# A change to a kernel

A Trainium2 kernel in raw Bass. Each change is traced through the code before it is run; then its result is given, and at the end why.

## The inputs

From the reference program:

~~~python
D_MODEL = 1024
BATCH = 1
SEQ = 512
DEPTH = 2
D_NSA = 512
D_LRU = 512
D_CONV = 512
D_MIX = D_NSA + D_LRU + D_CONV
HEAD_DIM = 64
N_HEADS = D_NSA // HEAD_DIM
N_KV = 2
N_REP = N_HEADS // N_KV
KV_W = N_KV * HEAD_DIM
L_CMP = 32
S_CMP = 16
CMP_HIDDEN = 256
L_SLC = 64
K_SEL = 16
WINDOW = 512
Q_BLOCK = 128
N_BRANCH = 3
ROPE_THETA = 10000.0
LRU_BLOCKS = 8
LRU_BLOCK_W = D_LRU // LRU_BLOCKS
LRU_CONV = 4
LRU_C = 8.0
CONV_K = 31
EPS = 1e-6
NEG = -1e30
FORCE = 1e4
COL_SIZES = (D_NSA, KV_W, KV_W, KV_W, KV_W, KV_W, KV_W, N_HEADS * N_BRANCH,
             D_NSA, D_LRU, D_LRU, D_CONV, D_CONV, D_CONV)
N_IN = D_NSA * 2 + KV_W * 6 + N_HEADS * N_BRANCH + D_LRU * 2 + D_CONV * 3
GRID_W = 64
MEM_LEN = 256
NEG_2 = -1e30
A_HEADS = 8
A_KV_HEADS = 2
B_HEADS = 8
B_KV_HEADS = 2
B_WINDOW = 128
C_HEADS = 8
C_Q_RANK = 256
C_KV_RANK = 128
C_NOPE = 64
C_ROPE = 32
C_V = 64
D_HEADS = 8
D_WIN_R = 8
D_WIN_C = 16
X_HEADS = 4
X_HEAD_DIM = 128
IN_AB = sum(AB_SIZES)
def setup_inputs(seed=0):
    out = dict(first_inputs(seed))
    for name, value in second_inputs(seed + 1).items():
        if name != "x":
            out[name + "_2"] = value
    return out
def setup_inputs(seed=0):
    import zlib
    import numpy as np
    out = dict(_drawn_inputs(seed))
    spreads = {}
    factors = {'norm_g': 3.485,
     'b_gate': 8.0,
     'cmp_pos': 8.0,
     'lru_b_a': 8.0,
     'lru_b_i': 8.0,
     'conv_dw_b': 3.587,
     'conv_ln_g': 6.511,
     'conv_ln_b': 7.163,
     'g_mix_2': 3.475,
     'g_qa_2': 8.0,
     'g_ka_2': 8.0,
     'sink_b_2': 64.0,
     'g_cq_2': 8.0,
     'g_ckv_2': 8.0,
     'rpb_d_2': 6.407,
     'g_xq_2': 7.287,
     'g_mem_2': 4.42}
    for name, (base, spread) in spreads.items():
        noise = np.random.default_rng([zlib.crc32(name.encode()), seed]).standard_normal(out[name].shape)
        drawn = base * np.exp(spread * noise) if base else spread * noise
        out[name] = __import__('jax').numpy.asarray(drawn.astype(out[name].dtype))
    for name, factor in factors.items():
        out[name] = (out[name] * factor).astype(out[name].dtype)
    return out
~~~

## The kernel

This version passes the check below. Parts that the changes do not touch are left out, as marked.

~~~python
from contextlib import ExitStack
import numpy as np
import concourse.bass as bass
from concourse import mybir
F32 = mybir.dt.float32
F32R = mybir.dt.float32r
I32 = mybir.dt.int32
ALU = mybir.AluOpType
ACT = mybir.ActivationFunctionType
AX = mybir.AxisListType
P = 128
T = 512
NT = T // P
D = 1024
DC = D // P
# ... lines 16 to 37 left out
LN_TILES = 44
# ... lines 39 to 42 left out
SCORES = (1, 2, 3)
# ... lines 44 to 50 left out
class Strip:
    def __init__(self, part, kind, idx, weight, layer, col, chunks, operand, width=P, cols=T, twice=False, stat=None):
        self.part, self.kind, self.idx, self.weight, self.layer = part, kind, idx, weight, layer
# ... lines 54 to 57 left out
        if kind in HEAD_KINDS:
            first = col - P * idx + HD * idx
            self.columns = np.concatenate([np.arange(first, first + HD), np.arange(first + 4 * HD, first + 5 * HD)])
class Piece:
    def __init__(self, at, k, m, w, strip):
        self.at, self.k, self.m, self.w, self.strip = at, k, m, w, strip
        self.whole = strip.whole
        self.pool = not self.whole and not (strip.part[0] in ("XK", "XV") and k)
def plan():
    strips = []
    def add(*a, **k):
        strips.append(Strip(*a, **k))
    for l in range(LAYERS):
# ... lines 71 to 83 left out
        for c in range(4):
            add(("PW", l), "pw2", c, "conv_w_pw2", l, P * c, 4, ("un", l))
        for c in range(DC):
            add(("OUT", l), "resid", c, "w_out", l, P * c, 12, ("mix", l), stat=("h1", l + 1) if l + 1 < LAYERS else ("h2", 0))
# ... lines 88 to 126 left out
    at, pieces = 0, []
    for n, s in enumerate(strips):
# ... lines 129 to 135 left out
    return strips, pieces, at
def part_range(strips, part):
    ns = [s.n for s in strips if s.part == part]
    return range(ns[0], ns[-1] + 1)
# ... lines 140 to 164 left out
def build(nc, stream, x_in, mem_in, pos_in, par_in, const_in, extra_in, lruw_in, bias_in, out, counts):
    STRIPS, PIECES, _ = plan()
    new = {}
    first_pass = counts is None
    with ExitStack() as ctx:
# ... lines 170 to 183 left out
        def after(topic, key=None):
            if key is None:
                return sem(topic), new[topic]["#"]
            if first_pass:
                return sem(topic), 1
            return sem(topic), counts[topic][key]
# ... lines 190 to 193 left out
        op_hi = sb("op_hi", [P, DC, T], F32R)
        op_lo = sb("op_lo", [P, DC, T], F32R)
        side_hi = sb("side_hi", [P, 11, T], F32R)
        side_lo = sb("side_lo", [P, 11, T], F32R)
# ... lines 198 to 211 left out
        PAD = CONV_K - 1
        CONV_W = 4 * (PAD + T)
        conv_area = sb("conv_area", [P, CONV_W + 5 * T])
        u_conv = conv_area[:, 0:CONV_W].rearrange("p (c t) -> p c t", c=4)
        acc = conv_area[:, CONV_W:CONV_W + 4 * T].rearrange("p (c t) -> p c t", c=4)
        TEMP = 11 * T
        temp = sb("temp", [P, TEMP])
# ... lines 219 to 225 stand in the diff
            return consts[:, a:a + w]
        def PR(name, l=0, i=0, w=1):
            a, _ = PARAM_AT[(name, l)]
            return par[:, a + i:a + i + w]
        ident = C("ident")
        def operand(name, k):
            kind = name[0]
            if kind in ("h1", "h2", "h3", "h4", "mix2"):
                return op_hi[:, k, :], op_lo[:, k, :]
            if kind == "mix":
                return (op_hi[:, k, :], op_lo[:, k, :]) if k < 4 else (side_hi[:, k - 4, :], side_lo[:, k - 4, :])
            if kind == "un":
                return op_hi[:, 4 + k, :], op_lo[:, 4 + k, :]
            if kind == "mix3":
                return op_hi[:, 4 + k, :], op_lo[:, 4 + k, :]
            if kind == "cq":
                return side_hi[:, 8 + k, :], side_lo[:, 8 + k, :]
            if kind == "ckv":
                return side_hi[:, 10, :], side_lo[:, 10, :]
            if kind == "act":
                return side_hi[:, k, :], side_lo[:, k, :]
            if kind == "mem":
                a, b = 7 + k // 2, MEM * (k % 2)
                return side_hi[:, a, b:b + MEM], side_lo[:, a, b:b + MEM]
# ... lines 250 to 252 left out
        kc_hi, kc_lo = (t[:, 8, 0:2 * CMP_PAD].rearrange("p (g n) -> p g n", g=2) for t in (side_hi, side_lo))
        def vz_of(v):
            return vz[:, v, :, :] if v < 4 else vz2[:, v - 4, :, :]
        def latent(h):
            return (op_hi, op_lo, h) if h < 4 else (side_hi, side_lo, h - 4)
        def tiles(part):
# ... lines 259 to 262 left out
            if kind == "NSA":
                for j in range(4):
                    for i, br in [(None, 0)] + [(i, br) for i in range(NT) for br in (1, 2)]:
                        for r in range(2):
# ... lines 267 to 269 left out
                            if br == 0:
                                qs = [slice(P * b, P * b + P) for b in range(NT)]
                                t.update(q=[qk(side_hi, side_lo, j, rows, q) for q in qs], k=(kc_hi[rows, r, :], kc_lo[rows, r, :]),
                                         nk=NT * CMP_PAD, mask=C("cmp_mask"), pos=r, gate=gates[:, :, 3 * h], cmp=True,
                                         pv=[(vcz[:, b, r, :], q) for b, q in enumerate(qs)])
                            else:
                                qs, nk = slice(P * i, P * i + P), P * (i + 1)
                                t.update(q=qk(side_hi, side_lo, j, rows, qs), k=qk(side_hi, side_lo, 3 + br, rows, slice(0, nk)),
# ... lines 278 to 283 left out
            elif kind in ("A2", "B2", "C2", "D2"):
                for j in range(4):
                    for i in range(NT):
                        for r in range(2):
# ... lines 288 to 291 left out
                            if kind in ("A2", "B2"):
                                first = 0 if kind == "A2" else 5
                                q = qk(side_hi, side_lo, first + j, rows, qs)
# ... lines 295 to 307 left out
                            else:
                                q = qk(side_hi, side_lo, j, rows, qs)
                                v, kchunk, yc = h, 4 + j, 4 + j
                                mask = bias_t[:, h % 4, 7 - 2 * i:15 - 2 * i, :].rearrange("p a b -> p (a b)")
                            k = qk(side_hi, side_lo, kchunk, rows, ks) if kind != "C2" else qk(hi, lo, 4 + c, rows, ks)
# ... lines 313 to 316 left out
            else:
                for pair in range(2):
                    for i in range(NT):
                        for r in range(2):
                            h = 2 * pair + r
                            qs = slice(P * i, P * i + P)
                            q = qk(side_hi, side_lo, h, slice(0, P), qs)
                            k = qk(side_hi, side_lo, 4 + pair, slice(0, P), slice(MEM * r, MEM * r + MEM))
# ... lines 325 to 376 left out
                return [(extra("rotc"), "krope")]
            return []
        UNITS = []
        for s in sorted(STRIPS, key=lambda s: (s.n + 3, 1) if s.kind in ("qn", "kn") else (s.n + 1, 0)):
            s.units = []
            for u in rope_units(s):
                s.units.append(len(UNITS))
                UNITS.append(u)
# ... lines 385 to 391 stand in the diff
        for l in range(LAYERS):
            if l == 0:
                PROGRAM += [("norm", ("h2", l), "g_mix", l), ("tables2", "1d"), ("strips", ("AB", 0)), ("end",), ("mem", l),
                            ("attend", ("AB2", 0))]
            else:
                PROGRAM += [("norm", ("h2", l), "g_mix", l)]
                PROGRAM += [("strips", ("DN", 0)), ("end",), ("attend", ("D2", 0)),
                            ("strips", ("C", 0)), ("end",), ("mem", l), ("attend", ("C2", 0))]
            PROGRAM += [("split", ("mix2", l), (7,)), ("strips", ("OUT2", l)), ("strips", ("XK", l)), ("strips", ("XV", l)),
                        ("strips", ("XQ", l)), ("end",), ("attend", ("X2", l)),
                        ("split", ("mix3", l), (2, 3)), ("strips", ("XO", l)), ("norm", ("h4", l), "g_ffn", l)]
            for half in range(2):
                PROGRAM += [("strips", ("FF", l, half)), ("strips", ("DOWN", l, half))]
# ... lines 405 to 412 left out
        for part, name in FACTOR.items():
            rng = part_range(STRIPS, part)
# ... lines 415 to 426 left out
        def op_free(name, c):
            kind, l = name
            if name in (("h1", 1), ("h2", 0)):
                i = 0 if kind == "h1" else 1
                return STRIPS[part_range(STRIPS, ("OUT", i))[-1]].pieces[0] if c < 4 else last_of(part_range(STRIPS, ("PW", i))[-1])
            if name == ("h2", 1):
                return last_of(part_range(STRIPS, ("FF", 0, 1))[-1])
            if kind == "h3":
                return STRIPS[part_range(STRIPS, ("OUT2", l))[-1]].pieces[c // 4]
            if kind == "h4":
                return last_of(part_range(STRIPS, ("XQ" if c < 4 else "XO", l))[-1])
# ... lines 438 to 442 left out
        for l in range(LAYERS):
            for part in ("XK", "XV"):
                for n in part_range(STRIPS, (part, l)):
                    EARLY[n] = ("h3", l), STRIPS[n].idx + (0 if part == "XK" else 4)
        GAINS = {"h1": "norm_g", "h2": "g_mix", "h3": "g_xq", "h4": "g_ffn"}
        def left_over(name):
            return [c for c in range(DC - 1) if (name, c) not in EARLY.values()]
        DEFER = {PROGRAM[i][1] for i in range(len(PROGRAM) - 1) if PROGRAM[i][0] == "strips" and PROGRAM[i + 1][0] == "norm"
                 and PROGRAM[i][1][0] in ("OUT", "XO", "DOWN")}
        BEFORE_ATTENTION = {PROGRAM[i][1] for i in range(len(PROGRAM) - 1) if PROGRAM[i][0] == "strips" and PROGRAM[i + 1][0] == "end"
                            and PROGRAM[i][1][0] != "PW"}
        FOLLOWS = {}
# ... lines 455 to 465 stand in the diff
        ATT, Y_GROUP, at_tile, at_group = {}, {}, 0, 0
        held = {}
        for step in PROGRAM:
            if step[0] == "attend":
                ts = tiles(step[1])
# ... lines 471 to 477 stand in the diff
                    t["first"], t["last"] = t["pos"] == 0, t["pos"] == t["size"] - 1
                    at_tile += 1
                    at_group += t["last"]
                    for c in t["chunks"]:
                        Y_GROUP[family, c] = t["g"]
                ATT[step[1]] = ts
        ENDS = 0
        for i, step in enumerate(PROGRAM):
# ... lines 486 to 496 left out
        def last_of(n):
            return STRIPS[min(n, len(STRIPS) - 1)].pieces[-1]
# ... lines 499 to 502 left out
        def mixed_chunk(name, k):
            if name[0] == "mix":
                return (4, 0, 8)[k // 4] + k % 4
            return (k + 4) % 8 if name == ("mix2", 1) else k
        def extras(part):
            ex = {}
            def at(i, *stage):
                ex.setdefault(i, []).append(stage)
            kind = part[0]
            if kind == "NSA":
                l = part[1]
                at(8, "ln_sum", l)
                at(10, "ln_mean", l)
                at(12, "ln_spread", l)
# ... lines 517 to 524 stand in the diff
                at(35, "ln_spread_factor", l)
                for j in range(3):
                    at(18 * (j + 1) + 9, "split", ("mix", l), 4 + j)
            elif kind == "AB2":
                for k in range(7):
                    at(8 * (k + 1) + 8, "split", ("mix2", 0), k)
            elif kind == "D2":
                for g in range(2):
# ... lines 533 to 535 left out
            elif kind == "C2":
                for k in range(6):
                    at(18 + k, "split", ("mix2", 1), k)
                at(32, "split", ("mix2", 1), 6)
            elif kind == "X2":
                for k in range(2):
                    at(16 + k, "split", ("mix3", part[1]), k)
# ... lines 543 to 576 left out
        def first_strip(name):
            return next(s.n for s in STRIPS if s.operand == name)
# ... lines 579 to 602 left out
        def direct(s):
            if s.kind in ("qd", "xq"):
                c = s.idx
                return side_hi[:, c, :], side_lo[:, c, :]
            if s.kind == "kd":
                return side_hi[:, 4 + s.idx, :], side_lo[:, 4 + s.idx, :]
            c, a = 4 + s.idx // 2, MEM * (s.idx % 2)
            return side_hi[:, c, a:a + MEM], side_lo[:, c, a:a + MEM]
        def cmp_strip(l, kv, c):
            return next(s.n for s in STRIPS if s.part == ("B", l) and s.kind == "cmp1" and s.idx == (kv, c))
# ... lines 613 to 624 left out
        def _(sp):
# ... lines 626 to 642 left out
            def swap_rows(n):
                u = STRIPS[n].units[0]
                sp.wait_ge(*after("head_normed" if STRIPS[n].kind in ("qn", "kn") else "strip_taken", n))
# ... lines 646 to 652 left out
            rng = part_range(STRIPS, ("AB", 0))
            for u in range(len(UNITS)):
                for s in STRIPS[rng[0]:rng[-1] + 1]:
                    if u in s.units:
                        m = s.n + 2 if s.kind in ("qn", "kn") else s.n
                        swaps.setdefault(min(last_of(m) + 10, last_of(rng[-1]) + 8), []).append(s.n)
# ... lines 659 to 667 left out
        def _(pe):
# ... lines 669 to 689 left out
                _, _, nt, _, _, r, _ = sums_of(("first", 0))
                pe.wait_ge(*after("factor", ("first", 0)))
                for i in range(nt):
                    ins = pe.matmul(bank[5][:, P * i:P * i + P], r[:, i:i + 1].to_broadcast([P, P]), ident, start=True, stop=True)
                ins.then_inc(*mark("first_spread", 0))
            def strip(n, fresh, between, held=None):
                s = STRIPS[n]
                if held is not None:
# ... lines 698 to 703 stand in the diff
                    if s.whole:
                        pe.wait_ge(*after(f"weights_in{p % RAW_RING}", p))
                    else:
                        pe.wait_ge(*after(split_topic(p), p))
                    for k in range(k0, k0 + m):
                        if k in between:
                            between[k]()
                        if fresh and s.operand[0] == "cmp":
                            pe.wait_ge(*after("cmp_blocks", s.operand[1:]))
                        elif fresh and s.operand[0] == "hid":
                            pe.wait_ge(*after("cmp_silu", (s.operand[1:], k)))
                        elif fresh:
                            pe.wait_ge(*after("operand", (s.operand, k)))
                        cols = slice((k - k0) * w, (k - k0) * w + w)
                        if s.whole:
                            ins = pe.matmul(dst, w_raw[:, p % RAW_RING, cols], whole_operand(s.operand, k), start=(k == 0), stop=(k == s.chunks - 1))
                        else:
                            j = SLOT_OF[p]
                            ins = three(dst, (w_hi[:, j, cols], w_lo[:, j, cols]), operand(s.operand, k), k == 0, k == s.chunks - 1)
                        if k == k0 + m - 1:
                            ins.then_inc(*mark("weights_used", p))
                        yield k
            def side(n):
                s = STRIPS[n]
                if ends_norm(s):
                    head_sum(n)
                rotate(n)
                if s.n in TURNS:
                    src, _ = turn_src(s)
                    pe.wait_ge(*after("latent_raw" if s.kind == "ukv" else "strip_taken", n))
                    if s.turn >= 2:
                        pe.wait_ge(*after("v_stored", s.turn - 2))
                    for b in range(s.cols // P):
                        dst = bank[4 + s.turn % 2]
                        if s.kind == "ukv":
                            ins = pe.transpose(dst[:, P * b + HD:P * b + P], src[HD:P, P * b:P * b + P], ident[HD:P, HD:P])
                        else:
                            ins = pe.transpose(dst[:, P * b:P * b + P], src[:, P * b:P * b + P], ident)
                    ins.then_inc(*mark("v_turned", s.turn))
                if s.kind == "cmp2" and s.idx == 1:
                    pe.wait_ge(*after("strip_taken", n))
                    for g in range(2):
                        ins = pe.transpose(bank[6][0:N_CMP, HD * g:HD * g + HD], vcr[0:HD, N_CMP * g:N_CMP * g + N_CMP], ident[0:HD, 0:HD])
                    ins.then_inc(*mark("vc_turned", s.layer[0]))
                if s.kind == "g":
                    l = s.layer
                    pe.wait_ge(*after("gates_sig", l))
                    for i in range(NT):
                        ins = pe.transpose(bank[6][:, 24 * i:24 * i + 24], gsb[:, P * i:P * i + P], ident[0:24, 0:24])
                    ins.then_inc(*mark("gates_turned", l))
            def rotate(n):
                s = STRIPS[n]
                for u in s.units:
# ... lines 757 to 759 left out
                    pe.wait_ge(*after("latent_raw" if s.kind == "uq" else "strip_taken", n))
# ... lines 761 to 778 left out
            def late(n):
                s = STRIPS[n]
                if s.kind == "u_lru":
                    l, c = s.layer, s.idx
# ... lines 783 to 796 left out
                    for e in range(w):
                        f = r[:, w * i + e:w * i + e + 1].to_broadcast([P, P // w])
                        ins = pe.matmul(bank[6][P // w * e:P // w * e + P // w, P * i:P * i + P], f, ident, start=True, stop=True)
                ins.then_inc(*mark("head_spread", n))
            begun = {}
            def drain(part, steps):
                first = FOLLOWS[part]
                for r in steps:
# ... lines 805 to 811 stand in the diff
                steps = DRAIN[part[0]]
                def scores(pair):
# ... lines 814 to 821 stand in the diff
                        pe.wait_ge(*after("rope_keys", 1))
                    if pair[0]["cmp"]:
                        for b in range(NT):
                            for x, y in ((0, 0), (0, 1), (1, 0)):
                                for t in pair:
                                    dst = score_bank(t)[:, CMP_PAD * b:CMP_PAD * b + CMP_PAD]
                                    ins = pe.matmul(dst, t["q"][b][x], t["k"][y], start=(x + y == 0), stop=(x == 1))
                                    if x == 1 and b == NT - 1:
# ... lines 830 to 865 left out
                                value(t, b)
                    else:
                        for t in pair:
                            for b in blocks:
                                value(t, b)
                pairs = [ts[i:i + 2] for i in range(0, len(ts), 2)]
                for i in range(len(ts) + OUT_LAG + 1):
                    if i % 2 == 0:
# ... lines 874 to 879 stand in the diff
                            for t in pairs[s - TURN_LAG]:
                                turn(t)
                        if VALUE_LAG <= s < len(pairs) + VALUE_LAG:
                            values(pairs[s - VALUE_LAG])
                    for stage in between.get(i, ()):
                        extra_stage(*stage)
                drain(part, steps[3])
            def extra_stage(kind, l, c=None):
# ... lines 888 to 905 left out
            for step in PROGRAM:
                kind = step[0]
                if kind == "strips":
                    rng = part_range(STRIPS, step[1])
                    for n in rng:
# ... lines 911 to 918 left out
                        for _ in begun.pop(n, None) or strip(n, STRIPS[n].operand not in seen, between):
                            pass
                        seen.add(STRIPS[n].operand)
                        stages(n, rng, side, late)
                    flush(rng, side, late)
                elif kind == "attend":
                    attend(step[1])
# ... lines 926 to 931 left out
        def _(act):
            state = {"split": 0}
            def split_to(p_end):
                while state["split"] <= min(p_end, len(PIECES) - 1):
                    p = state["split"]
                    state["split"] += 1
                    if PIECES[p].whole:
                        continue
                    m, w, j = PIECES[p].m, PIECES[p].w, SLOT_OF[p]
                    act.wait_ge(*after(f"weights_in{p % RAW_RING}", p))
                    if BEFORE_IN_SLOT[p] is not None:
                        act.wait_ge(*after("weights_used", BEFORE_IN_SLOT[p]))
                    act.activation(w_hi[:, j, 0:m * w], w_raw[:, p % RAW_RING, 0:m * w], ACT.Copy
                                   ).then_inc(*mark("weights_high", p))
# ... lines 946 to 952 left out
            def norm(name, g, l, last):
# ... lines 954 to 957 left out
                else:
# ... lines 959 to 962 left out
                    evac(part_range(STRIPS, last)[-1])
                    for c in rest[len(ahead):] + [DC - 1]:
                        high_of(name, c)
                if name not in SOURCE:
                    split_to(last_of(first_strip(name) + 1))
                    for c in range(DC):
                        square(name, c, x_t[:, c, :])
            def high_of(name, c):
# ... lines 971 to 974 left out
                else:
                    act.wait_ge(*after("strip_taken", SOURCE[name][c]))
# ... lines 977 to 987 left out
            def evac(n):
                s = STRIPS[n]
                k = s.kind
                if k in ("z_lru", "z_conv", "z_nsa"):
                    c = s.idx + {"z_nsa": 0, "z_lru": 4, "z_conv": 8}[k]
                    act.wait_ge(*after("strip_taken", n))
                    act.activation(ybuf[:, c, :], ybuf[:, c, :], ACT.Silu).then_inc(*mark("z_silu", n))
                elif k == "glu_b":
                    act.wait_ge(*after("strip_taken", n))
                    act.activation(gb, gb, ACT.Sigmoid).then_inc(*mark("glu_sig", n))
                elif k == "g":
                    act.wait_ge(*after("strip_taken", n))
                    act.activation(gsb, gsb, ACT.Sigmoid, bias=PR("b_gate", s.layer)[0:24, :]).then_inc(*mark("gates_sig", s.layer))
                elif k in ("qn", "kn", "cq", "ckv"):
                    act.wait_ge(*after("strip_taken", n))
# ... lines 1003 to 1005 left out
                elif k == "cmp1":
                    kv, c = s.idx
                    act.wait_ge(*after("strip_taken", n))
                    act.activation(hid[:, c, :], hid[:, c, :], ACT.Silu).then_inc(*mark("cmp_silu", (s.layer, c)))
                elif k == "pw2":
                    act.wait_ge(*after("strip_taken", n))
                    high(("mix", s.layer), 8 + s.idx, mixed(("mix", s.layer), 8 + s.idx))
                elif k == "resid" and s.stat is not None:
                    act.wait_ge(*after("strip_taken", n))
# ... lines 1015 to 1028 left out
                elif k == "cmp2" and s.idx == 0:
                    act.wait_ge(*after("strip_taken", n))
                    act.activation(kc_hi[:, :, 0:N_CMP], kcr.rearrange("p (g n) -> p g n", g=2), ACT.Copy
                                   ).then_inc(*mark("kc_high", s.layer[0]))
                elif k in ("qd", "kd", "xq", "xk"):
                    act.wait_ge(*after("strip_taken", n))
                    hi, _ = direct(s)
                    act.activation(hi, raw[n % 2][:, 0:s.cols], ACT.Copy).then_inc(*mark("direct_high", n))
                elif k == "uq":
                    act.wait_ge(*after("weights_used", last_of(n)))
                    act.activation(RAW(n)[0:96, :], bank[n % 2][0:96, :], ACT.Copy).then_inc(*mark("latent_raw", n))
                elif k == "ukv":
                    act.wait_ge(*after("weights_used", last_of(n)))
# ... lines 1042 to 1044 left out
                elif k == "gate":
                    act.wait_ge(*after("strip_taken", n))
# ... lines 1047 to 1050 left out
            def side(n):
                s = STRIPS[n]
                if ends_norm(s):
                    _, _, v, r, _ = head_sums(n)
                    act.wait_ge(*after("head_mean", n))
                    act.activation(r, v, ACT.Sqrt).then_inc(*mark("head_root", n))
                if s.kind not in ("qn", "kn"):
                    roped(n)
            def roped(n):
                s = STRIPS[n]
                for u in s.units:
                    dst = UNITS[u][1]
                    if isinstance(dst, int):
                        act.wait_ge(*after("roped", u))
                        act.activation(side_hi[:, dst, :], rr, ACT.Copy).then_inc(*mark("roped_high", u))
# ... lines 1066 to 1069 left out
            def later(n):
# ... lines 1071 to 1073 left out
                if s.kind == "u_lru":
                    l, c = s.layer, s.idx
                    act.wait_ge(*after("lru_b2", (l, c)))
                    act.activation(gate_r, gate_r, ACT.Sqrt).then_inc(*mark("lru_root", (l, c)))
            def late(n):
# ... lines 1079 to 1083 left out
                if s.kind == "u_lru":
                    l, c = s.layer, s.idx
# ... lines 1086 to 1095 left out
            def attend(part):
                ts, between = ATT[part], extras(part)
# ... lines 1098 to 1110 left out
                    if t["sink"] is not None:
                        act.activation(sinks, t["sink"], ACT.Exp, bias=m).then_inc(*mark("sinks", a))
                def copy(t):
                    a = t["a"]
                    act.wait_ge(*after("probs_turned", a))
                    if a >= PT_RING:
                        act.wait_ge(*after("values", a - PT_RING))
                    n = P * (1 if t["cmp"] else len(t["pv"]))
# ... lines 1119 to 1125 stand in the diff
                        exps(ts[i])
                    for stage in between.get(i, ()):
                        extra_stage(*stage)
# ... lines 1129 to 1134 stand in the diff
                elif kind == "ln_factor":
                    act.wait_ge(*after("ln_mean_square", l))
                    act.activation(LN_R, LN_V, ACT.Sqrt).then_inc(*mark("ln_root", l))
                elif kind == "ln_silu":
                    act.wait_ge(*after("ln_scaled", (l, c)))
                    act.activation(acc[:, c, :], acc[:, c, :], ACT.Silu, scale=PR("ln_g", l, c), bias=PR("ln_b", l, c)
                                   ).then_inc(*mark("un_silu", (l, c)))
                elif kind == "ln_split":
                    act.wait_ge(*after("un_silu", (l, c)))
                    high(("un", l), c, acc[:, c, :])
            def split(name, k):
# ... lines 1146 to 1161 left out
            for at, step in enumerate(PROGRAM):
                kind = step[0]
                if kind == "tables":
                    act.wait_ge(*after("lam_abs", 0))
                    act.activation(small[:, 8:16], small[:, 0:8], ACT.Exp, scale=-1.0).then_inc(*mark("lam_exp", 0))
                    split_to(last_of(0))
                elif kind == "norm":
# ... lines 1169 to 1171 left out
                    norm(step[1], step[2], l, PROGRAM[at - 1][1] if PROGRAM[at - 1][0] == "strips" else None)
# ... lines 1173 to 1185 left out
                elif kind == "strips":
                    rng = part_range(STRIPS, step[1])
                    most = last_of(rng[-1]) if step[1] in BEFORE_ATTENTION else len(PIECES)
                    for n in rng:
                        split_to(min(last_of(n + 1), most))
                        if step[1] in FACTOR and n == FACTOR_STRIP[FACTOR[step[1]]][2]:
                            if step[1] == ("A", 0):
                                split_to(last_of(n + 2))
                            factor_root(FACTOR[step[1]])
                            split_to(min(last_of(n + 2), last_of(n) + SPLIT_RING))
# ... lines 1196 to 1200 left out
                        split_to(min(last_of(n + 2), last_of(n) + SPLIT_RING, most))
                        evac(n)
                        if n in EARLY:
                            high_of(*EARLY[n])
                        stages(n, rng, side, late, later)
                        if step[1] == ("A", 0) and n == rng[0] + 6:
                            sines()
                    else:
                        flush(rng, side, late, later)
                elif kind == "attend":
                    attend(step[1])
                elif kind == "split":
                    for k in step[2]:
                        split(step[1], k)
# ... lines 1215 to 1220 left out
        def _(dve):
            state = {"split": 0}
# ... lines 1223 to 1225 left out
            def split_to(p_end):
                while state["split"] <= min(p_end, len(PIECES) - 1):
                    p = state["split"]
                    state["split"] += 1
                    if PIECES[p].whole or PIECES[p].pool:
                        continue
                    n, j = PIECES[p].m * PIECES[p].w, SLOT_OF[p]
                    dve.wait_ge(*after("weights_high", p))
                    dve.tensor_tensor(w_lo[:, j, 0:n], w_raw[:, p % RAW_RING, 0:n], w_hi[:, j, 0:n].bitcast(F32), ALU.subtract
                                      ).then_inc(*mark("weights_split", p))
# ... lines 1236 to 1251 left out
            def norm(name, g, l, last):
                if name == ("h1", 0):
                    for c in range(DC):
                        low_of(name, c)
                    split_to(last_of(first_strip(name) + 1))
# ... lines 1257 to 1259 left out
                n = part_range(STRIPS, last)[-1]
# ... lines 1261 to 1263 left out
                side(n)
# ... lines 1265 to 1300 left out
            def evac(n):
                s = STRIPS[n]
                k = s.kind
                dve.wait_ge(*after("weights_used", last_of(n)))
                src = strip_bank(n)
                if k in ("z_lru", "z_conv", "z_nsa"):
                    c = s.idx + {"z_nsa": 0, "z_lru": 4, "z_conv": 8}[k]
                    scaled(n, ybuf[:, c, :]).then_inc(*mark("strip_taken", n))
                elif k == "u_lru":
                    l, c = s.layer, s.idx
                    scaled(n, u_lru[:, LRU_K - 1:]).then_inc(*mark("strip_taken", n))
                    dve.wait_ge(*after("strip_taken", n))
# ... lines 1313 to 1320 left out
                elif k == "glu_b":
                    scaled(n, gb).then_inc(*mark("strip_taken", n))
                elif k == "glu_a":
                    l, c = s.layer, s.idx
                    u = u_conv[:, c, PAD:]
                    scaled(n, u).then_inc(*mark("strip_taken", n))
                    dve.wait_ge(*after("strip_taken", n))
# ... lines 1328 to 1330 left out
                elif k in ("q", "k_s", "k_w", "k_c", "qr", "kr", "krope"):
                    rows = 96 if k == "krope" else P
                    scaled(n, RAW(n)[0:rows, :], rows).then_inc(*mark("strip_taken", n))
                elif k == "uq":
                    dve.wait_ge(*after("latent_raw", n))
                    dve.tensor_tensor(rr2[s.idx % 2][0:96, :], src[0:96, :], cos_t[0:96, :], ALU.mult).then_inc(*mark("strip_taken", n))
                elif k in ("v_s", "v_w", "v", "vd"):
                    scaled(n, turn_src(s)[0]).then_inc(*mark("strip_taken", n))
                elif k == "v_c":
                    scaled(n, vcb).then_inc(*mark("strip_taken", n))
                elif k == "g":
                    scaled(n, gsb, 24).then_inc(*mark("strip_taken", n))
                elif k in ("qn", "kn", "cq", "ckv"):
                    scaled(n, HN(n)).then_inc(*mark("strip_taken", n))
                elif k == "cmp1":
                    dve.tensor_copy(hid[:, s.idx[1], :], src[:, 0:62]).then_inc(*mark("strip_taken", n))
                elif k == "cmp2":
                    l = s.layer[0]
                    if s.idx == 0:
                        dve.tensor_copy(kcr, src[:, 0:62]).then_inc(*mark("strip_taken", n))
# ... lines 1351 to 1357 left out
                    else:
                        dve.tensor_copy(vcr, src[:, 0:62]).then_inc(*mark("strip_taken", n))
                elif k == "pw2":
                    c = 8 + s.idx
                    dve.tensor_tensor(ybuf[:, c, :], src[:, :], ybuf[:, c, :], ALU.mult).then_inc(*mark("strip_taken", n))
                elif k == "resid":
                    dve.tensor_tensor(x_t[:, s.idx, :], src[:, :], x_t[:, s.idx, :], ALU.add).then_inc(*mark("strip_taken", n))
                elif k in ("qd", "kd", "xq", "xk"):
                    f = mstd if k == "xk" else None
                    scaled(n, raw[n % 2][:, 0:s.cols], P, f).then_inc(*mark("strip_taken", n))
# ... lines 1368 to 1370 left out
                elif k == "xv":
                    scaled(n, XV(s.idx), P, mstd).then_inc(*mark("strip_taken", n))
                elif k == "ukv":
                    hi, lo, c = latent(s.idx)
                    dve.wait_ge(*after("direct_high", n))
                    dve.tensor_tensor(lo[0:HD, 4 + c, :], src[0:HD, :], hi[0:HD, 4 + c, :].bitcast(F32), ALU.subtract).then_inc(*mark("strip_taken", n))
                elif k == "gate":
                    scaled(n, gbuf[s.idx % 2]).then_inc(*mark("strip_taken", n))
                elif k == "up":
                    scaled(n, upb).then_inc(*mark("strip_taken", n))
                    dve.wait_ge(*after("strip_taken", n))
# ... lines 1382 to 1413 left out
            def side(n):
# ... lines 1415 to 1419 left out
                if s.kind == "cmp1" and s.idx == (0, 1):
                    cmp_blocks(s.layer[0], 1)
                if s.kind == "pw2":
                    low(("mix", s.layer), 8 + s.idx, mixed(("mix", s.layer), 8 + s.idx))
# ... lines 1424 to 1449 left out
                if s.kind == "cmp2" and s.idx == 1:
                    dve.wait_ge(*after("vc_turned", s.layer[0]))
# ... lines 1452 to 1454 left out
                if s.kind == "g":
                    l = s.layer
# ... lines 1457 to 1464 left out
            def rope(n):
                s = STRIPS[n]
                for u in s.units:
# ... lines 1468 to 1488 left out
                    if isinstance(dst, int):
                        dve.wait_ge(*after("roped_high", u))
                        settle(dve.tensor_tensor(side_lo[:, dst, :], rr, side_hi[:, dst, :].bitcast(F32), ALU.subtract))
                    elif dst == "cmp":
                        cmp_blocks(s.layer, 0)
            def later(n):
                if STRIPS[n].kind in ("qn", "kn"):
                    rope(n)
                if STRIPS[n].kind == "u_lru":
                    l, c = STRIPS[n].layer, STRIPS[n].idx
# ... lines 1499 to 1502 left out
            def last(n):
                s = STRIPS[n]
                if s.kind == "u_lru":
                    l, c = s.layer, s.idx
# ... lines 1507 to 1520 left out
            def cmp_blocks(l, kv):
                if kv == 1:
                    dve.wait_ge(*after("weights_used", last_of(cmp_strip(l, 0, 1))))
# ... lines 1524 to 1534 left out
            def attend(part):
                ts, between = ATT[part], extras(part)
# ... lines 1537 to 1588 left out
                def output(t):
                    g, w = t["g"], t["width"]
                    dve.wait_ge(*after("values", t["a"]))
                    o = bank[6 + g % 2][:, 0:T if t["gate"] is not None else P if w == HD else 2 * P]
                    if t["gate"] is not None:
                        ins = dve.tensor_tensor(t["y"], o, t["y"], ALU.mult)
                    else:
                        ins = dve.tensor_copy(t["y"], o if w == HD else o.rearrange("p (r q) -> p r q", r=2))
# ... lines 1597 to 1603 stand in the diff
                        normed(ts[i - NORM_LAG:i - NORM_LAG + 2])
                    if OUT_LAG <= i < len(ts) + OUT_LAG and ts[i - OUT_LAG]["last"]:
                        output(ts[i - OUT_LAG])
                    for stage in between.get(i - LOW_LAG, ()):
                        if stage[0] in ("split", "ln_split"):
                            extra_stage(*stage)
                    for stage in between.get(i, ()):
                        if stage[0] not in ("split", "ln_split"):
                            extra_stage(*stage)
# ... lines 1613 to 1618 stand in the diff
                elif kind == "ln_mean":
                    dve.wait_ge(*after("ln_sum", l))
                    dve.tensor_scalar(LN_MEAN, bank[0][:, 0:NT], 1.0 / 512, None, ALU.mult).then_inc(*mark("ln_mean", l))
                elif kind == "ln_centre":
                    dve.wait_ge(*after("ln_spread", l))
                    dve.tensor_tensor(acc[:, c, :], acc[:, c, :], bank[0][:, :], ALU.subtract).then_inc(*mark("ln_centred", (l, c)))
                elif kind == "ln_factor":
                    dve.wait_ge(*after("ln_var", l))
# ... lines 1627 to 1633 left out
                elif kind == "ln_scale":
                    dve.wait_ge(*after("ln_spread_factor", l))
                    dve.tensor_tensor(acc[:, c, :], acc[:, c, :], bank[0][:, :], ALU.mult).then_inc(*mark("ln_scaled", (l, c)))
                elif kind == "ln_split":
# ... lines 1638 to 1699 left out
            for at, step in enumerate(PROGRAM):
                kind = step[0]
                if kind == "tables":
                    decay()
                    split_to(last_of(0))
                elif kind == "norm":
                    l = step[3]
                    norm(step[1], step[2], l, PROGRAM[at - 1][1] if PROGRAM[at - 1][0] == "strips" else None)
# ... lines 1708 to 1712 left out
                elif kind == "strips":
                    rng = part_range(STRIPS, step[1])
                    most = last_of(rng[-1]) if step[1] in BEFORE_ATTENTION else len(PIECES)
                    for n in rng:
                        split_to(min(last_of(n + 1), most))
                        if step[1] in FACTOR and n == FACTOR_STRIP[FACTOR[step[1]]][2]:
                            factor(FACTOR[step[1]])
                            split_to(min(last_of(n + 2), last_of(n) + SPLIT_RING))
                            dve.wait_ge(*after("factor_in", FACTOR[step[1]]))
                        if step[1] in DEFER and n == rng[-1]:
                            side(n - 1)
# ... lines 1724 to 1726 left out
                            evac(n)
                            break
                        evac(n)
                        split_to(min(last_of(n + 2), last_of(n) + SPLIT_RING, most))
                        stages(n, rng, side, late, later, last)
# ... lines 1732 to 1738 left out
                    else:
                        flush(rng, side, late, later, last)
                elif kind == "attend":
                    attend(step[1])
                elif kind == "split":
# ... lines 1744 to 1754 left out
        def _(pool):
# ... lines 1756 to 1783 left out
            def rope_keys(half):
                if half == 0:
                    krope = next(s for s in STRIPS if s.kind == "krope")
                    pool.wait_ge(*after("roped", krope.units[0]))
                    pool.wait_ge(*after("weights_used", last_of(part_range(STRIPS, ("DN", 0))[-1])))
# ... lines 1789 to 1791 left out
                pool.wait_ge(*after("weights_split_pool", last_of(part_range(STRIPS, ("C" if half else "DN", 0))[-1])))
# ... lines 1793 to 1799 left out
            ends = {part_range(STRIPS, ("B", l))[-1]: l for l in range(LAYERS)}
            keys = {part_range(STRIPS, (part, 0))[-1]: half for half, part in enumerate(("DN", "C"))}
            for p, q in enumerate(PIECES):
# ... lines 1803 to 1807 left out
                if p == last_of(2):
                    decay()
                if q.strip.n in ends and p == q.strip.pieces[-1]:
                    layer_norm(ends[q.strip.n])
                if q.strip.n in keys and p == q.strip.pieces[-1]:
                    rope_keys(keys[q.strip.n])
# ... lines 1814 to 1850 left out
def pack_weights(a):
    strips, pieces, size = plan()
# ... lines 1853 to 1857 left out
    for s in strips:
        if isinstance(s.weight, tuple):
            name, half = s.weight
            w = a[name][s.layer][FH * P * half:FH * P * (half + 1)]
        else:
            w = a[s.weight][s.layer]
# ... lines 1864 to 1877 left out
        at, w = PARAM_AT[(name, l)]
# ... lines 1879 to 1935 left out
~~~

## The check

Each version is built for the chip and then run in the instruction-level simulator with its race detector on. The run must end, and the outputs must be finite and agree with the reference within bounds. A version can fail by a data race, a semaphore race, a deadlock, NaN or inf, wrong values, a read of memory that it has not written, or a refusal by the build. The simulator fills memory that was never written with NaN and refuses most reads of bytes that still belong to an earlier tile. The race detector takes semaphore waits and drains, with what follows from them, as order. Queue order serves between TensorE's matmuls and transposes, except in the row-tile case below; on another engine it does not order a compute instruction's write after an earlier compute instruction's read, whatever the distance. It also counts as data races, when nothing orders them, two engines on one PSUM bank and 32-partition quadrant, reads included; two matmuls from different row tiles of one tiling mode into one bank and quadrant; and two Pool instructions in which different Q7 cores both read or both write the same 16 partitions, the cores being counted from each operand's start partition. A wait on an engine's compute instruction covers its earlier compute instructions. Most reads of SBUF or PSUM bytes last written under another tensor's name are refused, padding included.

## Change 1, to the kernel above

~~~diff
--- before.py
+++ after.py
@@ -219,7 +219,7 @@
         def tmp(i, n=T):
             return temp[:, i * T:i * T + n]
         def strip_bank(n):
-            return bank[2 if n == 2 else n % 2]
+            return bank[0 if STRIPS[n].kind == "pw2" else 2 if n == 2 else n % 2]
         bank = [ctx.enter_context(nc.psum_tensor(f"bank{i}", [P, T], F32)) for i in range(8)]
         def C(name):
             a, w = CONST_AT[name]
@@ -385,7 +385,7 @@
         PROGRAM = [("tables",)]
         for l in range(LAYERS):
             PROGRAM += [("norm", ("h1", l), "norm_g", l), ("strips", ("A", l)), ("strips", ("B", l)), ("end",),
-                        ("attend", ("NSA", l)), ("split", ("mix", l), (7,)), ("strips", ("PW", l))]
+                        ("attend", ("NSA", l)), ("split", ("mix", l), (7,))]
             if l == 1:
                 PROGRAM += [("tables2", "2d")]
             PROGRAM += [("strips", ("OUT", l))]
@@ -455,11 +455,15 @@
         for i, step in enumerate(PROGRAM):
             if step[0] == "attend":
                 FOLLOWS[step[1]] = next(part_range(STRIPS, st[1])[0] for st in PROGRAM[i:] if st[0] == "strips")
-        DRAIN = {"NSA": ((), (), (0, 0), (0, 0, 1, 1, 1, 1)),
+        DRAIN = {"NSA": ((0, 0, 0), (0, 0), (0, 0), (1, 1, 1, 1)),
                  "AB2": ((0, 0), (0, 0, 0), (0, 1, 1), (1, 1, 1, 1, 0, 1)),
                  "C2": ((0, 0), (0, 0, 0), (0, 1, 1), (1, 1, 1, 1, 0, 1)),
                  "D2": ((0,), (0,), (1,), ()),
                  "X2": ((), (), (), (0, 0, 1, 1))}
+        PW_STEPS = {}
+        for c in range(4):
+            for at in (25 + 3 * c, 26 + 3 * c):
+                PW_STEPS[at] = c
         TURNS = [s.n for s in STRIPS if s.kind in ("v_s", "v_w", "v", "vd", "ukv", "xv")]
         for i, n in enumerate(TURNS):
             STRIPS[n].turn = i
@@ -471,7 +475,7 @@
                 family = {"NSA": ("mix", step[1][1]), "X2": ("mix3", step[1][1]), "AB2": ("mix2", 0)}.get(step[1][0], ("mix2", 1))
                 for t in ts:
                     t["a"], t["g"] = at_tile, at_group
-                    banks = SCORES if step[1][0] == "NSA" and at_tile - ts[0]["a"] < LN_TILES else SCORES + (0,)
+                    banks = SCORES if step[1][0] == "NSA" else SCORES + (0,)
                     t["bank"] = banks[(at_tile - ts[0]["a"]) % len(banks)]
                     t["held"] = held.get(t["bank"])
                     held[t["bank"]] = at_tile
@@ -517,8 +521,11 @@
                 for c in range(4):
                     at(14 + c, "ln_centre", l, c)
                     at(37 + c, "ln_scale", l, c)
-                    at(72 + c // 2, "ln_silu", l, c)
-                    at(74 + c // 2, "ln_split", l, c)
+                    at(44, "ln_silu", l, c)
+                    at(46 + c // 2, "ln_split", l, c)
+                    at(54 + 6 * c, "pw_out", l, c)
+                    at(56 + 6 * c, "pw_high", l, c)
+                    at(58 + 6 * c, "pw_low", l, c)
                     at(48 + c, "split", ("mix", l), c)
                 at(30, "ln_var", l)
                 at(32, "ln_factor", l)
@@ -698,6 +705,10 @@
                     pe.wait_ge(*after("maxed", held))
                 if n > 2:
                     pe.wait_ge(*after("strip_taken", n - 2))
+                if n > 2 and STRIPS[n - 1].kind == "pw2":
+                    pe.wait_ge(*after("strip_taken", n - 1))
+                if s.kind == "pw2" and s.idx == 0:
+                    pe.wait_ge(*after("ln_scaled", (s.layer, 3)))
                 dst = strip_bank(n)[0:s.out, 0:s.cols]
                 for p in s.pieces:
                     k0, m, w = PIECES[p].k, PIECES[p].m, PIECES[p].w
@@ -805,7 +816,7 @@
                     n = first + r
                     if n not in begun:
                         held = [t["a"] for t in ATT[part] if t["bank"] == n % 2]
-                        begun[n] = strip(n, True, {}, held[-1])
+                        begun[n] = strip(n, True, {}, held[-1] if held else None)
                     next(begun[n])
             def attend(part):
                 ts, between = ATT[part], extras(part)
@@ -814,8 +825,6 @@
                     for t in pair:
                         if t["held"] is not None:
                             pe.wait_ge(*after("maxed", t["held"]))
-                        if part[0] == "NSA" and t["a"] == ts[LN_TILES]["a"]:
-                            pe.wait_ge(*after("ln_scaled", (part[1], 3)))
                     if part[0] == "C2" and pair is pairs[0]:
                         pe.wait_ge(*after("rope_keys", 0))
                     if part[0] == "C2" and pair is pairs[8]:
@@ -874,6 +883,12 @@
                         s = i // 2
                         if s < len(pairs):
                             scores(pairs[s])
+                        if part[0] == "NSA" and s in PW_STEPS:
+                            n = part_range(STRIPS, ("PW", part[1]))[PW_STEPS[s]]
+                            if n not in begun:
+                                begun[n] = strip(n, True, {})
+                            next(begun[n])
+                            next(begun[n])
                         if len(pairs) <= s < len(pairs) + 3:
                             drain(part, steps[s - len(pairs)])
                         if TURN_LAG <= s < len(pairs) + TURN_LAG:
@@ -1119,7 +1134,9 @@
                     act.activation(PT[a % PT_RING][:, 0:n], bank[4 + a % 2][:, 0:n], ACT.Copy).then_inc(*mark("probs_copied", a))
                 for i in range(len(ts) + OUT_LAG + 1):
                     if i == OUT_LAG + 3:
-                        split_to(last_of(FOLLOWS[part] + 1))
+                        split_to(last_of(FOLLOWS[part] - 1 if part[0] == "NSA" else FOLLOWS[part] + 1))
+                    if i == 74 and part[0] == "NSA":
+                        split_to(last_of(FOLLOWS[part]) + 1)
                     if 2 * TURN_LAG <= i < len(ts) + 2 * TURN_LAG:
                         copy(ts[i - 2 * TURN_LAG])
                     if i < len(ts):
@@ -1129,6 +1146,8 @@
             def extra_stage(kind, l, c=None):
                 if kind == "split":
                     split(l, c)
+                elif kind == "pw_high":
+                    evac(part_range(STRIPS, ("PW", l))[c])
                 elif kind == "bias_load":
                     act.wait_ge(*after("maxed", ATT["D2", 0][8 * l + 7]["a"]))
                     load_bias(1, 2 * l, 2 * l + 2)
@@ -1597,7 +1616,9 @@
                     ins.then_inc(*mark("outputs_taken", g))
                 for i in range(len(ts) + OUT_LAG + 1):
                     if i == OUT_LAG + 3:
-                        split_to(last_of(FOLLOWS[part] + 1))
+                        split_to(last_of(FOLLOWS[part] - 1 if part[0] == "NSA" else FOLLOWS[part] + 1))
+                    if i == 74 and part[0] == "NSA":
+                        split_to(last_of(FOLLOWS[part]) + 1)
                     if i < len(ts):
                         maxed(ts[i])
                     if NORM_LAG <= i < len(ts) + NORM_LAG and i % 2 == 1:
@@ -1613,6 +1634,10 @@
             def extra_stage(kind, l, c=None):
                 if kind == "split":
                     low(l, c, mixed(l, c))
+                elif kind == "pw_out":
+                    evac(part_range(STRIPS, ("PW", l))[c])
+                elif kind == "pw_low":
+                    side(part_range(STRIPS, ("PW", l))[c])
                 elif kind == "bias_scale":
                     dve.wait_ge(*after(f"bias_in1{2 * l}", 0))
                     scale_bias(c)
~~~

### Trace

1. The diff, hunk by hunk.
 - `strip_bank`: every pw2 strip goes to bank 0.
 - PROGRAM: `("strips", ("PW", l))` is removed, so PW is no longer a step of its own.
 - DRAIN "NSA" is reshaped. PW_STEPS maps pair steps 25,26 / 28,29 / 31,32 / 34,35 to c = 0..3.
 - NSA score banks are always 1,2,3.
 - `extras`: ln_silu moves to 44 and ln_split to 46/47. New stages are pw_out at 54+6c, pw_high at 56+6c and pw_low at 58+6c.
 - PE `strip`: added waits on strip_taken n-1 after a pw2 strip, and on ln_scaled 3 before the first one.
 - `drain`: `held` may be None.
 - `scores`: the ln_scaled wait at LN_TILES is removed.
 - PE `attend`: two `next` calls per PW step.
 - Act and DVE: new split_to bounds, with a second call at i == 74. Act pw_high calls `evac`. DVE pw_out calls `evac` and pw_low calls `side`.

2. Tile count for NSA: per j there are 1 + 4·2 = 9 entries of two r, so 18 tiles; four j give 72 tiles and 36 pairs. PW_STEPS ends at 35, which is the last pair. Each PW strip has `4` chunks, and two steps of two `next` calls consume k = 0..3. `then_inc(*mark("weights_used", p))` runs before the yield of k = 3, so leaving the generator unexhausted loses no increment.

3. Does bank 0 collide? The layer norm uses bank 0 for ln_mean, ln_spread and ln_spread_factor. PW strip 0 waits on `after("ln_scaled", (s.layer, 3))`, the last printed reader (stage 40), and a wait on a DVE instruction covers earlier DVE ones. Score tiles no longer take bank 0, so the removed wait in `scores` has nothing left to guard. Between PW strips, strip n waits on strip_taken n-1, the DVE read of bank 0 in the pw2 branch. Bank 0 closes there.

4. Does the operand arrive before PE at i = 50? Act produces the un high parts at i = 46 and 47; DVE produces the low parts LOW_LAG later. PE issues `scores(pairs[25])` (tiles 50 and 51) before the PW chunk, so DVE can run through the `maxed` calls up to tile 51. The value of LOW_LAG is left out; a small lag leaves no cycle. `pe.wait_ge(*after("operand", (s.operand, k)))` is the data wait.

5. Does the split ring lock? `STRIPS[...OUT2...].pieces[c // 4]` indicates pieces of four chunks, so each PW strip has one piece and four are split at OUT_LAG + 3. The unchanged AB2 call splits two eight-chunk OUT2 strips there, also four pieces, long before PE uses them. Four therefore fit. At i = 74 the bound is last_of(FOLLOWS)+1: three pieces of the first OUT strip plus one. Their slot predecessors are at most PW pieces, the last used by PE at step 35, i = 70. DVE's pw_out for c = 3 is at i = 72, before its own 74. No lock shows.

6. Do the late stages run? The earlier version had ln_split at 75, with DVE running it at 75 + LOW_LAG inside `range(len(ts) + OUT_LAG + 1)`. With any lag of at least one, pw_low at 58 + 18 = 76 also fits. Drain for OUT: `held[-1] if held else None` covers bank 0, which no NSA tile now holds.

7. Where does the PW output go? The Act pw2 branch reads: `high(("mix", s.layer), 8 + s.idx, mixed(("mix", s.layer), 8 + s.idx))`. The DVE side reads: `low(("mix", s.layer), 8 + s.idx, ...)`. The operand map for mix is `side_hi[:, k - 4, :], side_lo[:, k - 4, :]` for k ≥ 4. So k = 8..11 land in side chunks 4, 5, 6 and 7. The body of `high` is left out, but the OUT matmuls read the operand through this map, so that is where the bytes must go.

8. Who else uses side chunks 4 and 5 during NSA? `k=qk(side_hi, side_lo, 3 + br, rows, slice(0, nk))` with br = 1 and 2 gives chunks 4 and 5: the rotated selected and window keys, read for every j. The j = 3 group is tiles 54..71: 54,55 cmp; 56,57 br 1 block 0; 58,59 br 2; 60,61 br 1 block 1; then on to 68,69 br 1 block 3 and 70,71 br 2 block 3. These keys are live until pair 35.

9. Timing by hand for c = 0. Act runs pw_high at i = 56, after exps of tile 56, and overwrites side_hi chunk 4. DVE runs pw_low at i = 58, after `maxed(ts[58])`, and overwrites side_lo chunk 4. PE still has br 1 pairs 30, 32 and 34 to score from chunk 4, and pair 28 is barely issued. For c = 1, Act at i = 62 overwrites chunk 5, while tiles 62,63, 66,67 and 70,71 read it.

10. Could some wait order these? Act's `evac` waits on strip_taken of PW 0, a DVE step at i = 54 whose own wait is weights_used at PE step 26 (i = 52). That covers PE only up to about pair 26. exps(56) covers the scores of tile 56 but not the final matmul of its partner 57. In the other direction, PE tile 60 waits on `maxed` of its bank's previous holder, tile 57 (three-bank ring), which precedes DVE's pw_low at i = 58. A wait inside `high` for the last key reader is not printed; at i = 56 it would stop Act short of the probabilities PE needs to get there, giving a hang instead. The printed lines name none.

11. Did the earlier version need such a wait? There PW came as a strips step after `attend`, so its weights_used followed every NSA score in PE order (the Trainium skill's TensorE page says matmuls complete in program order), and weights_used and strip_taken carried that order to DVE and Act. Moving the strips into the attention removed it. Chunks 6 and 7 have no printed reader in NSA and are not needed for the finding.

12. Ranking. The writes to side_hi and side_lo chunks 4 and 5 fall while PE is still reading them as keys, with no printed wait between; the race detector should report that. Where some later tile happens to be ordered after the write, the scores would use wrong keys, so wrong values stand behind the race. A hang needs an unprinted wait. The forecast is a data race on the side key chunks.

Verdict before the run: it fails with a data race (chance of passing: 6 in 100).

### Result

The version failed with a data race.

~~~text
RaceCondition: Single-core race (core 0)
READ(side_lo) without proper synchronization with prior op WRITE(side_lo) which is DVE instruction #548, but this READ is only synchronized with DVE instructions through #547.
Prior Instruction I-20710 : DVE TensorTensor wait:S[s_operand_high]>=19 out=[dt.float32r@side_lo_set+2048:[[5632, 128], [1, 512]]] in=[dt.float32@ybuf_set+4096:[[6144, 128], [1, 512]], dt.float32@side_hi_set+2048:[[5632, 128], [1, 512]]] op=AluOpType.subtract  update:S[s_operand]++1
Current Instruction I-3431 :  PE Matmult out=[dt.float32@bank1_set:[[512, 128], [1, 256]]] in=[dt.float32r@side_lo_set+2048:[[5632, 64], [1, 256]], dt.float32r@side_hi_set+1664:[[5632, 64], [1, 128]]] start_tensor_calc=False stop_tensor_calc=False tile_size=(64, 128) tile_position=(0, 0) 
~~~

## Trying a fix

Step 9 found it: DVE #548 is pw_low of c = 0 (side_lo+2048, chunk 4); the PE read is tile 60, bank 1, 256 keys. Step 5 missed a hang: Act splits OUT at 74, but its copy at 72 needs PE's turn after the drain at step 36.

~~~diff
--- before.py
+++ after.py
@@ -525,6 +525,6 @@
                     at(46 + c // 2, "ln_split", l, c)
                     at(54 + 6 * c, "pw_out", l, c)
-                    at(56 + 6 * c, "pw_high", l, c)
-                    at(58 + 6 * c, "pw_low", l, c)
+                    at((72, 73, 68, 74)[c], "pw_high", l, c)
+                    at((74, 75, 70, 76)[c], "pw_low", l, c)
                     at(48 + c, "split", ("mix", l), c)
                 at(30, "ln_var", l)
@@ -1136,5 +1136,5 @@
                     if i == OUT_LAG + 3:
                         split_to(last_of(FOLLOWS[part] - 1 if part[0] == "NSA" else FOLLOWS[part] + 1))
-                    if i == 74 and part[0] == "NSA":
+                    if i == 72 and part[0] == "NSA":
                         split_to(last_of(FOLLOWS[part]) + 1)
                     if 2 * TURN_LAG <= i < len(ts) + 2 * TURN_LAG:
~~~

At 72 Act's copy waits on a PE turn issued after the scores of pair 35, so the high writes follow every key read; the low writes follow the high ones. Splitting OUT at the top of 72 comes before that copy, and its slots need at most PW 3, used at PE step 35. DVE's split call skips pool pieces and stays. The risk is a left-out reader of chunks 6 and 7 or an unseen ring limit. Chance of passing: 72 in 100.

The patched version passed the check.

The run confirms the patched version, which was not run on a chip: nothing reported remains. It does not test the hunks apart, so it proves neither the hang nor the need for the split at 72. The patch cures the fault. The try's "the high writes follow every key read" holds for c = 0, 1 and 3 only: c = 2 keeps its high write at i = 68, which nothing printed orders after the scores of pair 35. That write goes to chunk 6, where no printed line reads keys during NSA. It gives up the overlap of the first two strips' high and low writes with the last scores; the matmuls stay inside. That the slots need at most PW 3 rests on left-out slot assignments. No further place shows.

## Why change 1 failed

The rule is that a chunk may take new bytes only after its last reader, and that another engine needs a wait to know this. It comes from the operand map: `side_hi[:, k - 4, :], side_lo[:, k - 4, :]` sends mix 8 and 9 to the chunks that `k=qk(side_hi, side_lo, 3 + br, ...)` still reads. Before the change PW followed the attention, so its matmuls came after every score in PE's order, and `weights_used` and `strip_taken` carried that to DVE and Act.

The second rule, which the code gives and no run showed alone, is that an engine must produce what a drain needs before it waits on work queued behind that drain.

On a chip the harm is real (not run): the overview page says the engines run in parallel and meet only through semaphores, so tile 60 can score against PW output, and ordering the read after the write would make that certain.

The trace in hindsight. The forecast was right. Steps 7 to 9 decided it: mix k = 8 lands in side chunk 4, whose br 1 keys are still due for pairs 30, 32 and 34.

Step 5's "No lock shows" is false, and with it step 12's "A hang needs an unprinted wait". Step 5 looked only at slot predecessors and left out that PE's drain at pair step 36 comes before its turns, one of which Act's `copy` at i = 72 waits for. The race at tile 60 comes earlier and was reported, so no run showed the lock. In the patched version Act splits at the top of i = 72, before that `copy`.

Step 4 left `LOW_LAG` open, step 5 inferred the piece size from `pieces[c // 4]`, and step 10 could not see the body of `high`. The result settles the last: no wait there orders this write with tile 60. Step 10's account omitted that PE also waits on `maxed` of tile 58 before tile 60, which changes nothing. No race on `side_hi`, which steps 9 and 12 name too, was reported.

To carry over. When a stage is moved from after an attention into it, follow its output through the operand map to the physical chunk and list the readers of that chunk still to come, since the old place in the program may have been all that ordered them. Check too that no engine waits for work queued behind a drain before it has produced what that drain needs.
